# A change to a kernel

A Trainium2 kernel in raw Bass. Each change is traced through the code before it is run; then its result is given, and at the end why.

## The inputs

From the reference program:

~~~python
D_MODEL = 1024
BATCH = 1
SEQ = 512
DEPTH = 1
N_META = 16
GRID_W = 64
MLA_HEADS = 8
MLA_NOPE = 64
MLA_ROPE = 32
MLA_V = 64
MLA_QK = MLA_NOPE + MLA_ROPE
Q_LORA = 384
KV_LORA = 256
NA_HEADS = 8
NA_HEAD_DIM = 64
NA_MAX_ROWS = 8
NA_KW = 16
D_FF = 2816
Q_BLOCK = 128
ROPE_THETA = 10000.0
EPS = 1e-6
MLA_WIDTH = MLA_HEADS * MLA_V
NA_WIDTH = NA_HEADS * NA_HEAD_DIM
IN_SPLITS = (Q_LORA, KV_LORA, MLA_ROPE, NA_WIDTH, NA_WIDTH, NA_WIDTH, D_MODEL, D_MODEL)
IN_WIDTH = Q_LORA + KV_LORA + MLA_ROPE + 3 * NA_WIDTH + 2 * D_MODEL
kernel_name = 'hybrid_mla_natten_macaron_block'
_drawn_inputs = setup_inputs
def setup_inputs(seed: int = 0) -> dict:
    key = jax.random.key(seed)
    ks = jax.random.split(key, 24)
    def dense(k, shape, fan_in):
        return jax.random.normal(k, shape, jnp.float32) * fan_in ** -0.5
    def gain(k, shape):
        return 1.0 + 0.02 * jax.random.normal(k, shape, jnp.float32)
    L = DEPTH
    return {
        'x': jax.random.normal(ks[0], (BATCH, SEQ, D_MODEL), jnp.float32),
        'meta_tokens': jax.random.normal(ks[1], (N_META, D_MODEL), jnp.float32),
        'ffn1_norm': gain(ks[2], (L, D_MODEL)),
        'ffn1_w_gate': dense(ks[3], (L, D_MODEL, D_FF), D_MODEL),
        'ffn1_w_up': dense(ks[4], (L, D_MODEL, D_FF), D_MODEL),
        'ffn1_w_down': dense(ks[5], (L, D_FF, D_MODEL), D_FF),
        'mix_norm': gain(ks[6], (L, D_MODEL)),
        'w_in': dense(ks[7], (L, D_MODEL, IN_WIDTH), D_MODEL),
        'mla_q_a_norm': gain(ks[8], (L, Q_LORA)),
        'mla_w_uq': dense(ks[9], (L, Q_LORA, MLA_HEADS * MLA_QK), Q_LORA),
        'mla_kv_a_norm': gain(ks[10], (L, KV_LORA)),
        'mla_w_ukv': dense(ks[11], (L, KV_LORA, MLA_HEADS * (MLA_NOPE + MLA_V)), KV_LORA),
        'mla_q_head_norm': gain(ks[12], (L, MLA_QK)),
        'mla_k_head_norm': gain(ks[13], (L, MLA_QK)),
        'na_q_head_norm': gain(ks[14], (L, NA_HEAD_DIM)),
        'na_k_head_norm': gain(ks[15], (L, NA_HEAD_DIM)),
        'na_rel_bias': 0.02 * jax.random.normal(ks[16], (L, NA_HEADS, 2 * NA_MAX_ROWS - 1, 2 * NA_KW - 1), jnp.float32),
        'w_branch_a': dense(ks[17], (L, MLA_WIDTH, D_MODEL), MLA_WIDTH),
        'w_branch_b': dense(ks[18], (L, NA_WIDTH, D_MODEL), NA_WIDTH),
        'w_out': dense(ks[19], (L, D_MODEL, D_MODEL), D_MODEL),
        'ffn2_norm': gain(ks[20], (L, D_MODEL)),
        'ffn2_w_gate': dense(ks[21], (L, D_MODEL, D_FF), D_MODEL),
        'ffn2_w_up': dense(ks[22], (L, D_MODEL, D_FF), D_MODEL),
        'ffn2_w_down': dense(ks[23], (L, D_FF, D_MODEL), D_FF),
    }
def setup_inputs(seed=0):
    import zlib
    import numpy as np
    out = dict(_drawn_inputs(seed))
    spreads = {}
    factors = {'ffn1_norm': 6.468,
     'mix_norm': 8.0,
     'mla_q_a_norm': 8.0,
     'mla_kv_a_norm': 8.0,
     'mla_q_head_norm': 8.0,
     'mla_k_head_norm': 8.0,
     'na_q_head_norm': 8.0,
     'na_k_head_norm': 8.0,
     'na_rel_bias': 60.853,
     'ffn2_norm': 20.24}
    for name, (base, spread) in spreads.items():
        noise = np.random.default_rng([zlib.crc32(name.encode()), seed]).standard_normal(out[name].shape)
        drawn = base * np.exp(spread * noise) if base else spread * noise
        out[name] = __import__('jax').numpy.asarray(drawn.astype(out[name].dtype))
    for name, factor in factors.items():
        out[name] = (out[name] * factor).astype(out[name].dtype)
    return out
~~~

## The kernel

This version passes the check below. Parts that the changes do not touch are left out, as marked.

~~~python
from contextlib import ExitStack
import numpy as np
import concourse.bass as bass
from concourse import mybir
F32 = mybir.dt.float32
F32R = mybir.dt.float32r
BF16 = mybir.dt.bfloat16
ALU = mybir.AluOpType
ACT = mybir.ActivationFunctionType
AX = mybir.AxisListType
P = 128
D = 1024
DK = D // P
SEQ = 512
META = 16
T = SEQ + META
HALF = T // 2
# ... lines 18 to 21 left out
PIECE = 1024
SLOTS = 3
HEADS = 8
PAIRS = HEADS // 2
QK = 96
NOPE = 64
ROPE = 32
HD = 64
# ... lines 30 to 34 left out
G_FFN1, G_MIX, G_FFN2, G_QA, G_KVA, G_NAQ, G_NAK, G_MQ, G_MK = 0, 8, 16, 24, 27, 29, 30, 31, 32
C_FFN1 = 0
C_LAT = C_FFN1 + 3 * FC
C_NA = C_LAT + 6
C_V = C_NA + 3 * PAIRS
C_GATE = C_V + 1
C_OUT = C_GATE + 3 * DK
# ... lines 42 to 53 stand in the diff
T_PAIR, FILL_PAIR = 2, 3
UNITS = 10
PROB = (0, 1, 2, 0, 1, 2, 0, 1, 2, 3)
PROB_USER = ("T6", "T7", "T8p", "T0", "T1", "T2", "T3", "T4", "T5", "T9p")
PARTS = {"v": 5, "q": DK, "k": DK}
NA_KEYS = ((0, 0), (0, 2), (0, 3), (1, 4), (2, 4))
def psum_pair(name):
    return S_PAIR[name] if name in S_PAIR else T_PAIR if name[0] == "T" else FILL_PAIR
class Plan:
    def __init__(self, j, b, step, last):
        self.j, self.b = j, b
        work = [[(n, int(lo or 0), int(hi or 1)) for n, lo, hi in ((x + "::").split(":")[:3] for x in o.split())]
                for o in (step, last, DRAIN)]
        first = [w for w in work[0] if w[0][-1] != "p"]
# ... lines 68 to 73 stand in the diff
        if isinstance(i, int):
            return start + sum(n in names for step in self.jobs[:i] for n in step) + at
        per = sum(n in names for n in self.jobs[1])
        return start + sum(n in names for n in self.jobs[0]) - per + at + per * i
    def job(self, name, i):
        return self._count(self.j, i, {n for w in self.jobs for n in w}, name) + 1
    def prior(self, name, i):
        p = psum_pair(name)
        return self._count(self.b[p], i, {n for w in self.jobs for n in w if psum_pair(n) == p}, name)
    def at(self, name, i):
        return psum_pair(name), self.job(name, i), self.prior(name, i)
# ... lines 85 to 87 left out
def ds(start, n=1):
    return slice(start, start + n) if isinstance(start, int) else bass.ds(start, n)
def at_start(i):
    return isinstance(i, int) and i == 0
# ... lines 92 to 106 left out
def build(nc, weights, up_weights, xT, gains, mats, rope, mask, bias, out):
    n_pieces = weights.shape[0]
    assert n_pieces == N_PIECES
    with ExitStack() as ctx:
        def sb(name, shape, dt=F32):
            return ctx.enter_context(nc.sbuf_tensor(name, shape, dt))
        def sem(name):
            return ctx.enter_context(nc.semaphore(name))
        TILE = 4 * T
# ... lines 116 to 119 left out
        def at(name, byte, shape, dt=F32):
            return nc.alloc_sbuf_tensor_at(name, shape, dt, offset=byte)
# ... lines 122 to 155 left out
        rms = at("rms", take(TILE), [P, T])
        rstd = at("rstd", take(TILE), [P, T])
# ... lines 158 to 169 left out
        val = at("val", take(80 * P), [P, 5, 4 * P])
# ... lines 171 to 173 left out
        v_hi = at("v_hi", take(20 * P), [P, 5, P], F32R)
        v_lo = at("v_lo", take(20 * P), [P, 5, P], F32R)
# ... lines 176 to 182 left out
        m_k = at("m_k", next_at + 2 * TILE, [P, 2, T])
        na_q = at("na_q", next_at + TILE, [P, T])
        na_k = at("na_k", next_at + 3 * TILE, [P, T])
# ... lines 186 to 202 left out
        jobs = sem("pe_jobs")
        free = [sem(f"psum_free{p}") for p in range(4)]
# ... lines 205 to 218 left out
        up_split = sem("up_split")
        next_read = sem("next_read")
        lat_normed = sem("lat_normed")
        lat_hi_done = sem("lat_hi_done")
        lat_split = sem("lat_split")
        rms_read = sem("rms_read")
# ... lines 225 to 231 stand in the diff
        g_hi_done = sem("g_hi_done")
        g_split = sem("g_split")
        bias_loaded = sem("bias_loaded")
        bias_ready = sem("bias_ready")
        hid_split = sem("hid_split")
        def pair(p):
            return ps[:, 2 * p:2 * p + 2, 0:HALF]
# ... lines 239 to 244 left out
        def split_hi(c, i, left):
# ... lines 246 to 248 left out
            nc.scalar.activation(w_hi[:, s, :], w_raw[:, s, :], ACT.Copy).then_inc(hi_done, 1)
        def split_lo(c, i):
            s = c % SLOTS
            nc.vector.wait_ge(hi_done, c + 1 + 3 * i)
            nc.vector.tensor_tensor(w_lo[:, s, :], w_raw[:, s, :], w_hi[:, s, :],
                                    ALU.subtract).then_inc(lo_done, 1)
# ... lines 255 to 257 left out
        def three_passes(dst, w, r, first, last, rows=P):
# ... lines 259 to 265 left out
        def act_norm_squares(v, p, job, h_ready):
# ... lines 267 to 271 left out
            nc.scalar.wait_ge(jobs, job)
# ... lines 273 to 275 left out
        def pe_norm_sums(v, p, prior):
            wait(nc.tensor, free[p], prior)
# ... lines 278 to 283 left out
        def act_norm_hi(v):
            for m in range(DK):
                nc.scalar.wait_ge(xs_ready, DK * v + m + 1)
                nc.scalar.activation(x_hi[:, m, :], xs[:, m % 2, :], ACT.Copy).then_inc(x_hi_done, 1)
        def dve_norm(v, p, prior, g0):
            nc.vector.wait_ge(free[p], prior + 1)
            nc.vector.reciprocal(rstd[:], rms[:]).then_inc(rstd_ready, 1)
            nc.vector.wait_ge(rstd_ready, v + 1)
            for m in range(DK + 1):
                if m < DK:
                    wait(nc.vector, x_split, DK * v + m - 1)
                    nc.vector.scalar_tensor_tensor(xs[:, m % 2, :], h[:, m, :], gain[:, g0 + m:g0 + m + 1],
                                                   rstd[:], ALU.mult, ALU.mult).then_inc(xs_ready, 1)
                if m > 0:
                    nc.vector.wait_ge(x_hi_done, DK * v + m)
                    nc.vector.tensor_tensor(x_lo[:, m - 1, :], xs[:, (m - 1) % 2, :], x_hi[:, m - 1, :],
                                            ALU.subtract).then_inc(x_split, 1)
# ... lines 301 to 340 left out
        def act_ffn(c, b, j, f):
# ... lines 342 to 346 left out
            def hidden(i):
# ... lines 348 to 350 left out
                nc.scalar.activation(hid_hi[:], hid[:], ACT.Copy).then_inc(hid_hi_done, 1)
# ... lines 352 to 366 left out
        def dve_ffn(c, b, j, f):
            def up(i):
# ... lines 369 to 371 left out
                nc.vector.tensor_tensor(two(hid[:]), pair(1), two(silu[:]), ALU.mult).then_inc(free[1], 1)
            def down(i):
                for m in range(DK):
                    nc.vector.wait_ge(jobs, down_tile_job(j, m, i))
                    nc.vector.scalar_tensor_tensor(two(h[:, m, :]), pair(DOWN_PAIR[m]), 0.5, two(h[:, m, :]),
                                                   ALU.mult, ALU.add).then_inc(free[DOWN_PAIR[m]], 1)
# ... lines 378 to 391 left out
        def pool_ffn(f):
            with nc.gpsimd.Fori(0, FC) as i:
                nc.gpsimd.wait_ge(hid_hi_done, FC * f + 1 + i)
                nc.gpsimd.tensor_tensor(hid_lo[:], hid[:], hid_hi[:], ALU.subtract).then_inc(hid_split, 1)
        def ffn_h_ready(b):
            return [(free[DOWN_PAIR[m]], down_prior(b, m, FC) + 1) for m in range(DK)]
        def pe_latents(j, b):
# ... lines 399 to 407 left out
            for p, tiles, (last, prior) in ((2, range(QL), (3, b[3] + 1)), (3, range(QL, QL + KL), (1, b[1] + 2))):
                nc.tensor.wait_ge(free[last], prior)
# ... lines 410 to 415 left out
        def act_latents(j, b):
            for k in range(6):
                p = k % 4
                nc.scalar.wait_ge(jobs, j + 1 + k)
                if k == 0:
                    nc.scalar.activation(two(rot_k[NOPE:QK, :]), pair(p)[NOPE:QK], ACT.Copy,
                                         scale=gain[NOPE:QK, G_MK:G_MK + 1])
                    nc.scalar.activation(two(rot_sq[NOPE:QK, :]), pair(p)[NOPE:QK], ACT.Square).then_inc(free[p], 1)
# ... lines 424 to 427 left out
            for k, (p, width) in enumerate(((2, QL * P), (3, KL * P))):
                nc.scalar.wait_ge(jobs, j + 7 + k)
                nc.scalar.wait_ge(rms_read, k) if k else nc.scalar.wait_ge(rstd_ready, 2)
                nc.scalar.activation(two(rms[:]), pair(p), ACT.Sqrt, bias=eps[:, 0:1],
                                     scale=1.0 / width).then_inc(free[p], 1)
        def dve_latents(j, b):
            for k in range(6):
                split_lo(C_LAT + 3 + k, 0)
            for k, (p, g, tiles) in enumerate(((2, G_QA, range(QL)), (3, G_KVA, range(QL, QL + KL)))):
                nc.vector.wait_ge(free[p], b[p] + 2)
                nc.vector.reciprocal(rstd[:], rms[:]).then_inc(rms_read, 1)
                nc.vector.wait_ge(rms_read, k + 1)
                for t in tiles:
                    col = g + t - tiles[0]
                    nc.vector.scalar_tensor_tensor(lat[:, t, :], lat[:, t, :], gain[:, col:col + 1], rstd[:],
                                                   ALU.mult, ALU.mult).then_inc(lat_normed, 1)
                nc.vector.wait_ge(lat_normed, tiles[-1] + 1)
        STAT = 272
        NEXT = C_NA + 3
# ... lines 447 to 450 left out
        def pe_na_part(name, lo, hi, at, c, i):
            p, _, prior = at
            if lo == 0:
                nc.tensor.wait_ge(free[p], prior)
                if name != "st":
                    nc.tensor.wait_ge(lo_done, c + 1 + 3 * i)
            if name == "st":
                for x in range(5):
                    q0, n = block_at(x)
                    nc.tensor.matmul(ps[0:n, 2 * p, STAT + 2 * x:STAT + 2 * x + 2], sq[:, 1, q0:q0 + n],
                                     mat[:, 1, 0:P:HD], start=True, stop=True)
                for a in range(2):
                    mm = nc.tensor.matmul(pair(p)[:, a, :], mat[:, 1, :], sq[:, 0, a * HALF:(a + 1) * HALF],
                                          start=True, stop=True)
                mm.then_inc(jobs, 1)
                return
            for t in range(lo, hi):
                if name == "v":
                    q0, n = block_at(t)
                    dst = ps[0:n, 2 * p + (t == 0), P * max(t - 1, 0):P * max(t, 1)]
                    for k in range(DK):
                        mm = token_values(dst, n, q0, weight(c, k), x_tile(k), k == 0, k == DK - 1)
                else:
                    mm = three_passes(pair(p), weight(c, t), x_tile(t), t == 0, t == DK - 1)
            if hi == PARTS[name]:
                mm.then_inc(jobs, 1)
        def act_na_part(name, at, c, i, n, buffers_read):
            p, job, _ = at
            nc.scalar.wait_ge(jobs, job)
            if name == "v":
                nc.scalar.activation(val[:, 1:5, ds(P * n, P)], ps[:, 2 * p, :].rearrange("p (x f) -> p x f", f=P),
                                     ACT.Copy)
                nc.scalar.activation(val[0:META, 0, ds(P * n, P)], ps[0:META, 2 * p + 1, 0:P],
                                     ACT.Copy).then_inc(free[p], 1)
            elif name == "st":
                nc.scalar.activation(q_rms[:, 1:5, :],
                                     ps[:, 2 * p, STAT + 2:STAT + 10].rearrange("p (x e) -> p x e", e=2),
# ... lines 488 to 494 stand in the diff
            else:
                if name == "q" and buffers_read is not None:
                    nc.scalar.wait_ge(*buffers_read)
                dst, g, k = (na_q, G_NAQ, 1) if name == "q" else (na_k, G_NAK, 0)
                nc.scalar.activation(two(dst[:]), pair(p), ACT.Copy, scale=gain[:, g:g + 1])
                nc.scalar.activation(two(sq[:, k, :]), pair(p), ACT.Square).then_inc(free[p], 1)
            split_hi(c + 3, i, job)
        def dve_na_part(name, at, c, i, n):
# ... lines 503 to 514 stand in the diff
            nc.tensor.wait_ge(free[p], prior)
            if name == "V0":
                nc.tensor.wait_ge(lo_done, C_V + 1)
            if kind == "V":
                for a, x in enumerate(((0, 1), (2, 3), (4,))[e]):
                    q0, rows = block_at(x)
                    for t in range(KL):
                        mm = token_values(ps[0:rows, 2 * p + a, :], rows, q0, weight(C_V, t, 4 * P),
                                          (lat_hi[:, QL + t, :], lat_lo[:, QL + t, :]), t == 0, t == KL - 1)
            elif kind == "k":
# ... lines 525 to 530 left out
            elif kind == "q":
                for t in range(QL):
                    first = KL * P + 2 * QK * t + QK * e
                    w = [z[:, first:first + QK] for z in (up_hi, up_lo)]
                    mm = three_passes(pair(p), w, (lat_hi[:, t, :], lat_lo[:, t, :]), t == 0, t == QL - 1, QK)
            elif kind == "z":
                for x in range(5):
                    q0, rows = block_at(x)
                    nc.tensor.matmul(ps[0:rows, 2 * p, STAT + 2 * x:STAT + 2 * x + 2], sq[0:QK, 1, q0:q0 + rows],
                                     ones[0:QK, 0:2], start=True, stop=True)
# ... lines 541 to 543 left out
            else:
                src = m_q[:, e, :] if kind == "t" else rot_k
                for a in range(2):
                    mm = nc.tensor.matmul(pair(p)[0:QK, a, :], mat[NOPE:QK, 2, 0:QK],
                                          src[NOPE:QK, a * HALF:(a + 1) * HALF], start=True, stop=True)
            mm.then_inc(jobs, 1)
        def act_m_part(name, at, n, buffers_read):
            p, job, _ = at
            kind, e = name[0], int(name[1])
            if kind in "tR":
                return
            nc.scalar.wait_ge(jobs, job)
            if name == "V0":
                nc.scalar.wait_ge(na_sync.q_lo, 3 * PAIRS)
                nc.scalar.activation(val[0:META, 0, :], ps[0:META, 2 * p, :], ACT.Copy)
                nc.scalar.activation(val[:, 1, :], ps[:, 2 * p + 1, :], ACT.Copy).then_inc(free[p], 1)
            elif name == "V1":
                nc.scalar.activation(val[:, 2:4, :], ps[:, 2 * p:2 * p + 2, :], ACT.Copy).then_inc(free[p], 1)
            elif name == "V2":
                nc.scalar.activation(val[:, 4, :], ps[:, 2 * p, :], ACT.Copy).then_inc(free[p], 1)
                split_hi(C_V + 3, 0, job)
            elif kind == "k":
                nc.scalar.wait_ge(*buffers_read)
                nc.scalar.activation(m_k[NOPE:QK, e, :], rot_k[NOPE:QK, :], ACT.Copy)
                nc.scalar.activation(two(m_k[0:NOPE, e, :]), pair(p)[0:NOPE], ACT.Copy,
                                     scale=gain[0:NOPE, G_MK:G_MK + 1])
                nc.scalar.activation(two(sq[0:NOPE, 0, :]), pair(p)[0:NOPE], ACT.Square).then_inc(free[p], 1)
            elif kind == "q":
                nc.scalar.activation(two(m_q[0:QK, e, :]), pair(p)[0:QK], ACT.Copy, scale=gain[0:QK, G_MQ:G_MQ + 1])
                nc.scalar.activation(two(sq[0:QK, 1, :]), pair(p)[0:QK], ACT.Square).then_inc(free[p], 1)
            else:
# ... lines 575 to 581 stand in the diff
            rows = slice(NOPE, QK)
            nc.vector.tensor_tensor(two(rstd[rows, :]), pair(p)[rows], two(sin[rows, :]), ALU.mult).then_inc(free[p], 1)
            dve.after(nc.vector.tensor_tensor(dst, dst, cos[rows, :], ALU.mult))
            nc.vector.tensor_tensor(dst, dst, rstd[rows, :], ALU.add).then_inc(done, 1)
        def dve_m_part(name, at, n):
            p, job, prior = at
# ... lines 588 to 604 stand in the diff
        def dve_up_lo(n):
            nc.vector.wait_ge(up_hi_done, n + 1)
            nc.vector.tensor_tensor(up_lo[:], up_raw[:], up_hi[:], ALU.subtract).then_inc(up_split, 1)
        def pool_up_load(n, job):
# ... lines 609 to 628 stand in the diff
            act_up_hi(0)
        def act_rotary_squares(j_stat):
# ... lines 631 to 643 stand in the diff
            dve_turn(rot_k[NOPE:QK, :], p, rot_ready)
            nc.vector.wait_ge(rot_ready, 1)
        class Sync:
            def __init__(self, name):
                self.q_hi, self.q_lo = sem(f"{name}_split_hi"), sem(f"{name}_split_lo")
                self.bias = sem(f"{name}_exp_bias")
                self.exp = sem(f"{name}_exp")
# ... lines 651 to 653 left out
        na_sync, m_sync = Sync("na"), Sync("mla")
        def steps(eng, body):
            body(0)
            with eng.Fori(1, PAIRS - 1) as i:
                body(i)
            body(PAIRS - 1)
# ... lines 660 to 664 left out
        def splits_per_step(mla):
            return 5 if mla else 3
# ... lines 667 to 671 left out
        def pe_attention(mla, y, plan):
            def scores(u, i):
                e, x = divmod(u, 5)
                q0, n = block_at(x)
                p = S_PAIR[f"S{u}"]
                wait(nc.tensor, free[p], plan.prior(f"S{u}", i))
                if mla and x == 0:
                    nc.tensor.wait_ge(y.q_lo, 2 + 3 * e + 5 * i)
                elif u == 0:
                    nc.tensor.wait_ge(y.q_lo, 2 + 3 * i)
# ... lines 682 to 684 left out
                rows = slice(0, QK) if mla else slice(HD * e, HD * e + HD)
# ... lines 686 to 696 left out
            def transposes(name, i, step):
# ... lines 698 to 701 left out
                wait(nc.tensor, free[p], plan.prior(name, i))
# ... lines 703 to 710 left out
            def values(name, i, step):
                e = 1 if name == "PVp" else 0
                last = "T9p" if e else "T4"
                nc.tensor.wait_ge(free[psum_pair(last)], plan.prior(last, i) + 1)
                wait(nc.tensor, free[1], plan.prior(name, i))
                if not e:
                    nc.tensor.wait_ge(y.q_lo, splits_per_step(mla) * i + 3)
# ... lines 718 to 721 left out
                else:
                    groups = [(2, META, SEQ, [(0, META, SEQ)] + [
                        (1 + a, META + P * lo, P * (hi - lo)) for a, (lo, hi) in enumerate(NA_KEYS[1:])]),
                        (3, 0, META, [(0, 0, META)])]
                for bank, base, _, parts in groups:
                    for k, (a, q0, w) in enumerate(parts):
                        rows = slice(0, META if a == 0 else P)
                        hi, lo = (pm_hi[:].unsqueeze(1), pm_lo[:].unsqueeze(1)) if a == 0 else (p_hi, p_lo)
                        for t, (l, r) in enumerate(((v_hi, hi), (v_hi, lo), (v_lo, hi))):
                            mm = nc.tensor.matmul(ps[0:m, bank, q0 - base:q0 - base + w], l[rows, a, 0:m],
                                                  r[rows, max(a - 1, 0), q0:q0 + w], start=k == 0 and t == 0,
                                                  stop=k == len(parts) - 1 and t == 2)
                mm.then_inc(jobs, 1)
# ... lines 735 to 740 stand in the diff
                        transposes(name, i, before)
# ... lines 742 to 748 stand in the diff
            for name in ("T8p", "T9p"):
                transposes(name, PAIRS, PAIRS - 1)
            values("PVp", PAIRS, PAIRS - 1)
        def split_q_k(mla, e):
            if mla:
                return [(x[0:QK, e, :], m_s[k][0:QK, :], m_s[k + 1][0:QK, :]) for k, x in ((0, m_q), (2, m_k))]
            return [(x[:], na_s[k][:], na_s[k + 1][:]) for k, x in ((0, na_q), (2, na_k))]
        def next_free(mla, y, name, i):
            if not mla:
                return y.q_lo, 3 * i + 2
            return y.q_lo, 5 * i + (5 if name[-1] == "1" else 2)
        def act_attention(mla, y, plan):
            def split(e, i):
                if e:
                    nc.scalar.wait_ge(jobs, plan.job("S4", i))
# ... lines 764 to 770 stand in the diff
                    nc.scalar.activation(hi, src, ACT.Copy).then_inc(y.q_hi, 1)
            def exp(u, i):
                e, x = divmod(u, 5)
                n = block_at(x)[1]
                p = S_PAIR[f"S{u}"]
                nc.scalar.wait_ge(y.bias, UNITS * i + u + 1)
                if mla:
                    prob_free(nc.scalar, plan, u, i)
# ... lines 779 to 784 left out
            def hi_of_transposed(name, i, step):
                u = int(name[1])
                x = u % 5
                (q0, n), p = block_at(x), T_PAIR
                nc.scalar.wait_ge(jobs, plan.job(name, i))
                a, z = (0, 4) if mla else NA_KEYS[x]
                if z > a:
                    nc.scalar.activation(p_hi[:, a:z, q0:q0 + n], blocks(p, z - a, n), ACT.Copy)
                nc.scalar.activation(pm_hi[:, q0:q0 + n], ps[0:META, 2 * p + 1, 0:n],
                                     ACT.Copy).then_inc(y.p_hi, 1)
            def output(name, i, pair_no):
                e = 1 if name == "PVp" else 0
                rows = slice(HD * e, HD * e + HD)
                nc.scalar.wait_ge(jobs, plan.job(name, i))
                t = pair_no + 4 if mla else pair_no
                cuts = ((2, 0, 272), (3, 272, 256)) if mla else ((2, META, SEQ), (3, 0, META))
                for k, (bank, q0, w) in enumerate(cuts):
                    ins = nc.scalar.activation(o[rows, ds(t), q0:q0 + w].rearrange("p a t -> p (a t)"),
                                               ps[rows, bank, 0:w], ACT.Copy)
                ins.then_inc(free[1], 1)
            def step(i):
                split(0, i)
                if mla and not (isinstance(i, int) and i == PAIRS - 1):
                    act_up_hi(i + 1)
                if not mla and isinstance(i, int) and i == PAIRS - 1:
                    nc.scalar.wait_ge(rot_ready, 1)
# ... lines 811 to 831 stand in the diff
            steps(nc.scalar, step)
            hi_of_transposed("T8p", PAIRS, PAIRS - 1)
            hi_of_transposed("T9p", PAIRS, PAIRS - 1)
            output("PVp", PAIRS, PAIRS - 1)
        def prob_free(eng, plan, u, i):
            user = PROB_USER[u]
            if user in ("T6", "T7"):
                if not at_start(i):
                    eng.wait_ge(jobs, plan.job(user, i - 1))
            elif user[-1] != "p" or not at_start(i):
                eng.wait_ge(jobs, plan.job(user, i))
        def blocks(p, count, n):
            return ps[:, 2 * p, 0:P * count].rearrange("p (k q) -> p k q", q=P)[:, :, 0:n]
        def dve_attention(mla, y, plan):
            def split(e, i):
                first = splits_per_step(mla) * i + 3 * e
                for k, (src, hi, lo) in enumerate(split_q_k(mla, e)):
                    nc.vector.wait_ge(y.q_hi, first + k + 1)
                    nc.vector.tensor_tensor(lo, src, hi, ALU.subtract).then_inc(y.q_lo, 1)
            def top(u, i):
                e, x = divmod(u, 5)
                n = block_at(x)[1]
                p = S_PAIR[f"S{u}"]
                nc.vector.wait_ge(jobs, plan.job(f"S{u}", i))
                if mla:
                    dve.after(nc.vector.tensor_reduce(neg_max[0:n, u:u + 1], scores_at(mla, x, p), AX.XY, ALU.max,
                                                      negate=True))
                    nc.vector.tensor_tensor(exp_bias[0:n, u:u + 1], neg_max[0:n, u:u + 1],
                                            q_scale[0:n, x, e:e + 1], ALU.mult).then_inc(y.bias, 1)
# ... lines 861 to 863 left out
                if x == 0:
                    nc.vector.tensor_scalar(prob[0:n, PROB[u], 0:w], ps[0:n, 2 * p, 0:w], q_scale[0:n, x, e:e + 1],
                                            None, ALU.mult).then_inc(free[p], 1)
# ... lines 867 to 873 left out
                nc.vector.wait_ge(free[p], plan.prior(f"S{u}", i) + 1)
                nc.vector.tensor_reduce(neg_max[0:n, u:u + 1], prob[0:n, PROB[u], 0:w], AX.X, ALU.max,
                                        negate=True).then_inc(y.bias, 1)
            def normalise(u, i):
                x = u % 5
                n = block_at(x)[1]
                if mla:
                    nc.vector.wait_ge(free[S_PAIR[f"S{u}"]], plan.prior(f"S{u}", i) + 1)
                else:
                    nc.vector.wait_ge(y.exp, UNITS * i + u + 1)
                dve.after(nc.vector.reciprocal(exp_rec[0:n, u:u + 1], exp_sum[0:n, u:u + 1]))
                w = T if mla else na_width(x)
                nc.vector.tensor_scalar(prob[0:n, PROB[u], 0:w], prob[0:n, PROB[u], 0:w], exp_rec[0:n, u:u + 1], None,
                                        ALU.mult).then_inc(y.prob, 1)
            def lo_of_transposed(name, i, step):
                u = int(name[1])
                x = u % 5
                (q0, n), p = block_at(x), T_PAIR
                nc.vector.wait_ge(y.p_hi, UNITS * step + u + 1)
                a, z = (0, 4) if mla else NA_KEYS[x]
                if z > a:
                    nc.vector.tensor_tensor(p_lo[:, a:z, q0:q0 + n], blocks(p, z - a, n),
                                            p_hi[:, a:z, q0:q0 + n], ALU.subtract)
                nc.vector.tensor_tensor(pm_lo[:, q0:q0 + n], ps[0:META, 2 * p + 1, 0:n],
                                        pm_hi[:, q0:q0 + n], ALU.subtract).then_inc(free[p], 1)
            def step(i):
                if not at_start(i):
                    normalise(9, i - 1)
                nc.vector.reciprocal(q_scale[:], q_rms[:]).then_inc(y.scale, 1)
                nc.vector.wait_ge(y.scale, i + 1)
                split(0, i)
                if mla and not (isinstance(i, int) and i == PAIRS - 1):
                    dve_up_lo(i + 1)
                for name, lo, hi in plan.work[pair_of(i)]:
                    before = i - 1 if name[-1] == "p" else i
                    if name[0] == "S":
                        u = int(name[1])
# ... lines 911 to 929 stand in the diff
            dve.enter(per - 1, 0)
            step(0)
            dve.leave(1)
            with nc.vector.Fori(1, PAIRS - 1) as i:
                dve.enter(per, i - 1)
                step(i)
            dve.leave(PAIRS - 2)
            step(PAIRS - 1)
            normalise(9, PAIRS - 1)
            lo_of_transposed("T8p", PAIRS, PAIRS - 1)
            lo_of_transposed("T9p", PAIRS, PAIRS - 1)
        def pool_na_bias():
            def head(e, i):
                for r in range(ROWS):
                    if not (at_start(i) and e == 0):
                        if r == 0:
                            nc.gpsimd.wait_ge(bias_ready, 3 * (2 * i + e))
                    src = bias[ds(2 * i + e), :, :, (ROWS - 1 - r) * BLK:(2 * ROWS - 1 - r) * BLK]
                    nc.gpsimd.dma_start(raw_bias[BLK * r:BLK * (r + 1), :].rearrange("p (a k) -> p a k", a=3),
                                        src.rearrange("h c a k -> (h c) a k")).then_inc(bias_loaded, 16)
                if not at_start(i):
                    nc.gpsimd.wait_ge(na_sync.bias, UNITS * (i - 1) + 5 * e + 5)
                nc.gpsimd.wait_ge(bias_loaded, 16 * ROWS * (2 * i + e + 1))
                m0, b0 = 0, META
                for lo, hi in ((1, 3), (0, 3), (0, 2)):
                    w = P * (hi - lo)
                    nc.gpsimd.tensor_tensor(na_bias[:, e, b0:b0 + w], raw_bias[:, P * lo:P * hi],
                                            na_mask[:, m0:m0 + w], ALU.add).then_inc(bias_ready, 1)
                    m0, b0 = m0 + w, b0 + w + META
# ... lines 959 to 983 left out
        def act_merge(j, b):
            nc.scalar.wait_ge(free[1], b[1])
            for t in range(8):
                nc.scalar.activation(o_hi[:, t, :], o[:, t, :], ACT.Copy).then_inc(o_hi_done, 1)
            with nc.scalar.Fori(0, DK) as i:
# ... lines 989 to 994 left out
                nc.scalar.activation(g_hi[:, ds(i), :].rearrange("p a t -> p (a t)"), merged[:],
                                     ACT.Copy).then_inc(g_hi_done, 1)
                split_hi(C_GATE + 5, i, j + 4 + 4 * i)
        def dve_merge(j, b):
            for t in range(8):
                nc.vector.wait_ge(o_hi_done, t + 1)
                nc.vector.tensor_tensor(o_lo[:, t, :], o[:, t, :], o_hi[:, t, :], ALU.subtract).then_inc(o_split, 1)
            with nc.vector.Fori(0, DK) as i:
                split_lo(C_GATE + 3, i)
                split_lo(C_GATE + 4, i)
                for p, (part, gate) in enumerate(((part_a, gate_a), (part_b, gate_b))):
                    nc.vector.wait_ge(jobs, j + 3 + p + 4 * i)
                    nc.vector.wait_ge(free[p], b[p] + 1 + i)
                    nc.vector.tensor_tensor(two(part[:]), pair(2 + p), two(gate[:]), ALU.mult).then_inc(free[2 + p], 1)
# ... lines 1009 to 1012 left out
                nc.vector.tensor_tensor(g_lo[:, ds(i), :].rearrange("p a t -> p (a t)"), merged[:],
                                        g_hi[:, ds(i), :].rearrange("p a t -> p (a t)"),
                                        ALU.subtract).then_inc(g_split, 1)
# ... lines 1016 to 1036 left out
        b1, j1 = [0, 0, 1, 0], 1
# ... lines 1038 to 1049 left out
        def _(sp):
            def load_piece(c, i=0):
                s = c % SLOTS
                wait(sp, lo_done, c - 2 + 3 * i)
                sp.dma_start(w_raw[:, s, :], weights[ds(c + 3 * i)].rearrange("a p e -> (a p) e")).then_inc(loaded[s], 16)
# ... lines 1055 to 1060 left out
            sp.dma_start(cos[NOPE:QK, :], rope[0]).then_inc(load_c, 16)
            sp.dma_start(sin[NOPE:QK, :], rope[1]).then_inc(load_c, 16)
# ... lines 1063 to 1132 left out
        def _(pool):
            pool.memset(val[:, 0, :], 0.0).then_inc(pool_ready, 1)
# ... lines 1135 to 1139 left out
            for n in range(1, PAIRS):
                pool_up_load(n, na_plan.job("q1", PAIRS - 1) if n == 1 else m_plan.job("q1", n - 2))
            pool_ffn(1)
def token_order():
    real = np.arange(SEQ).reshape(8, 4, 16).transpose(1, 0, 2).reshape(-1)
    return real
def column_pieces(w):
    n = w.shape[1] // P
    return w.reshape(DK, P, n, P).transpose(2, 1, 0, 3).reshape(n, P, PIECE)
def ffn_pieces(gate, up, down):
    g, u, d = column_pieces(gate), column_pieces(up), down.reshape(FC, P, D)
# ... lines 1151 to 1154 left out
def up_pieces(a):
    uk = a["mla_w_ukv"][0].reshape(KL, P, PAIRS, 2, 2, NOPE)[:, :, :, :, 0]
    uq = a["mla_w_uq"][0].reshape(QL, P, PAIRS, 2 * QK)
    return np.ascontiguousarray(np.concatenate([
        uk.transpose(2, 1, 0, 3, 4).reshape(PAIRS, P, -1), uq.transpose(2, 1, 0, 3).reshape(PAIRS, P, -1)], 2))
def mixer_pieces(a):
    w = a["w_in"][0]
    lat, na, gates = w[:, :640], w[:, 672:2208], w[:, 2208:]
    rot = np.zeros((D, P), np.float32)
# ... lines 1164 to 1170 stand in the diff
    ab = column_pieces(np.concatenate([a["w_branch_a"][0], a["w_branch_b"][0]]))
    pieces.append(np.stack([ga, gb, ab], 1).reshape(-1, P, PIECE))
    pieces.append(column_pieces(a["w_out"][0]))
    return np.concatenate(pieces)
def gain_columns(a):
    whole = [a[n][0].reshape(-1, P) for n in ("ffn1_norm", "mix_norm", "ffn2_norm", "mla_q_a_norm", "mla_kv_a_norm")]
    heads = [np.tile(a[n][0], 2)[None] for n in ("na_q_head_norm", "na_k_head_norm")]
    heads += [np.concatenate([a[n][0], np.zeros(P - QK, np.float32)])[None] for n in ("mla_q_head_norm", "mla_k_head_norm")]
    return np.ascontiguousarray(np.concatenate(whole + heads).T)
def constant_matrices():
    m = np.zeros((P, 3, P), np.float32)
    m[:, 0] = np.eye(P)
# ... lines 1183 to 1187 left out
def rotary_tables(real):
    pos = np.concatenate([np.arange(META), META + real]).astype(np.float32)
    half = ROPE // 2
    inv = np.float32(10000.0) ** (-np.arange(half, dtype=np.float32) / half)
    angle = inv[:, None] * pos[None]
    return np.stack([np.tile(f(angle), (2, 1)) for f in (np.cos, np.sin)]).astype(np.float32)
def window_mask():
    parts = []
    for x in (1, 2, 4):
        lo, hi = NA_KEYS[x]
# ... lines 1198 to 1204 left out
def bias_diagonals(rel):
    heads, rows, reach = rel.shape
# ... lines 1207 to 1237 left out
~~~

## The check

Each version is built for the chip and then run in the instruction-level simulator with its race detector on. The run must end, and the outputs must be finite and agree with the reference within bounds. A version can fail by a data race, a semaphore race, a deadlock, NaN or inf, wrong values, a read of memory that it has not written, or a refusal by the build. The simulator fills memory that was never written with NaN and refuses most reads of bytes that still belong to an earlier tile.

## Change 1, to the kernel above

~~~diff
--- before.py
+++ after.py
@@ -42,12 +42,13 @@
 C_FFN2 = C_OUT + DK
 N_PIECES = C_FFN2 + 3 * FC
 UP_W = KL * P + QL * 2 * QK
-NA_STEP = ("v:0:1 T8p v:1:2 S0 T9p v:2:3 S1 v:3:5 PVp S2 T0 q:0:3 S3 T1 q:3:6 S4 T2 q:6:8 S5 T3 k:0:4 S6 T4 "
-           "k:4:8 S7 PV0 T5 st S8 T6 S9 T7")
-M_STEP = ("S0 T8p k0 T9p S1 q0 PVp S2 T0 z0 S3 T1 t0 S4 T2 k1 T3 S5 q1 S6 T4 z1 S7 PV0 T5 t1 S8 T6 S9 T7")
-NA_LAST = ("T8p k0 S0 T9p q0 S1 PVp S2 T0 z0 S3 T1 t0 S4 T2 V0 S5 T3 V1 S6 T4 V2 S7 PV0 T5 k1 S8 T6 q1 S9 T7 "
-           "z1 t1")
-M_LAST = "S0 T8p T9p S1 PVp S2 T0 S3 T1 S4 T2 T3 S5 S6 T4 S7 PV0 T5 S8 T6 S9 T7"
+NA_STEP = ("T8p q:0:3 S0 T9p q:3:6 S1 q:6:8 PVp S2 T0 k:0:2 S3 .v T1 k:2:4 S4 T2 k:4:6 S5 T3 k:6:8 S6 T4 "
+           "S7 PV0 st v:0:1 T5 v:1:2 S8 T6 v:2:3 .na S9 .nb T7 v:3:5")
+M_STEP = ("k0 T8p S0 T9p q0 S1 PVp z0 S2 t0 T0 S3 .v .a0 T1 .b0 S4 .s k1 T2 S5 q1 T3 S6 T4 z1 t1 S7 PV0 T5 .a1 S8 T6 .b1 "
+          "S9 T7")
+NA_LAST = ("T8p k0 S0 T9p q0 S1 PVp z0 S2 T0 t0 S3 .v .a0 T1 k1 .b0 S4 T2 q1 S5 V0 T3 z1 S6 t1 T4 .a1 S7 V1 PV0 .b1 T5 S8 V2 T6 "
+           "S9 T7")
+M_LAST = "T8p S0 T9p S1 PVp S2 T0 S3 .v T1 S4 .s T2 S5 T3 S6 T4 S7 PV0 T5 S8 T6 S9 T7"
 DRAIN = "T8p T9p PVp"
 S_PAIR = {"S0": 0, "S1": 1, "S2": 0, "PVp": 1, "S3": 0, "S4": 1, "S5": 0, "S6": 1, "S7": 0, "PV0": 1,
           "S8": 0, "S9": 1}
@@ -68,6 +69,7 @@
         self.work = [first, work[0], work[0], work[1], work[2]]
         self.jobs = [[n for n, lo, hi in w if hi == PARTS.get(n, 1) or (lo, hi) == (0, 1) and n not in PARTS]
                      for w in self.work]
+        self.jobs = [[n for n in names if n[0] != "."] for names in self.jobs]
     def _count(self, start, i, names, name):
         here = [n for n in self.jobs[i if isinstance(i, int) else 1] if n in names]
         at = here.index(name) if name in here else len([n for n in here if n in names])
@@ -225,7 +227,8 @@
         na_k_ready = sem("na_k_ready")
         rot_ready = sem("rot_ready")
         m_stat_read = sem("m_stat_read")
-        m_done = sem("m_done")
+        m_key_normed = sem("m_key_normed")
+        m_done = sem("m_query_turned")
         o_hi_done = sem("o_hi_done")
         o_split = sem("o_split")
         g_ready = sem("g_ready")
@@ -488,7 +491,7 @@
                                      ACT.Sqrt, bias=eps[:, 1:2])
                 nc.scalar.activation(q_rms[0:META, 0, :], ps[0:META, 2 * p, STAT:STAT + 2],
                                      ACT.Sqrt, bias=eps[0:META, 1:2])
-                nc.scalar.wait_ge(rms_read, 2 + n)
+                nc.scalar.wait_ge(rms_read, 2 + 2 * n)
                 nc.scalar.activation(two(rms[:]), pair(p), ACT.Sqrt, bias=eps[:, 0:1],
                                      scale=1.0 / HD).then_inc(free[p], 1)
                 return
@@ -503,12 +506,26 @@
             p, _, prior = at
             if name != "st":
                 split_lo(c + 3, i)
-                return
-            nc.vector.wait_ge(free[p], prior + 1)
-            nc.vector.reciprocal(rstd[:], rms[:]).then_inc(rms_read, 1)
-            nc.vector.wait_ge(rms_read, 3 + n)
-            nc.vector.tensor_tensor(na_k[:], na_k[:], rstd[:], ALU.mult).then_inc(na_k_ready, 1)
-            nc.vector.wait_ge(na_k_ready, n + 1)
+        def half_reciprocal(rows, second, count):
+            cols = slice(HALF * second, HALF * (second + 1))
+            nc.vector.reciprocal(rstd[rows, cols], rms[rows, cols]).then_inc(rms_read, 1)
+            if second:
+                nc.vector.wait_ge(rms_read, count)
+        def dve_na_key(at, n, second):
+            if not second:
+                nc.vector.wait_ge(free[at[0]], at[2] + 1)
+            half_reciprocal(slice(0, P), second, 2 + 2 * (n + 1))
+            if second:
+                nc.vector.tensor_tensor(na_k[:], na_k[:], rstd[:], ALU.mult).then_inc(na_k_ready, 1)
+                nc.vector.wait_ge(na_k_ready, n + 1)
+        def dve_m_key(at, n, e, second):
+            if not second:
+                nc.vector.wait_ge(free[at[0]], at[2] + 1)
+            half_reciprocal(slice(0, QK), second, 2 + 2 * PAIRS + 2 * (2 * n + e + 1))
+            if second:
+                nc.vector.tensor_tensor(m_k[0:QK, e, :], m_k[0:QK, e, :], rstd[0:QK, :],
+                                        ALU.mult).then_inc(m_key_normed, 1)
+                nc.vector.wait_ge(m_key_normed, 2 * n + e + 1)
         def pe_m_part(name, at, n):
             p, _, prior = at
             kind, e = name[0], int(name[1])
@@ -575,7 +592,7 @@
                 nc.scalar.activation(q_rms[:, 1:5, e], ps[:, 2 * p, STAT + 2:STAT + 10:2], ACT.Sqrt, bias=eps[:, 2:3])
                 nc.scalar.activation(q_rms[0:META, 0, e:e + 1], ps[0:META, 2 * p, STAT:STAT + 1], ACT.Sqrt,
                                      bias=eps[0:META, 2:3])
-                nc.scalar.wait_ge(rms_read, 2 + PAIRS + 2 * n + e)
+                nc.scalar.wait_ge(rms_read, 2 + 2 * (PAIRS + 2 * n + e))
                 nc.scalar.activation(two(rms[0:QK, :]), pair(p)[0:QK], ACT.Sqrt, bias=eps[0:QK, 0:1],
                                      scale=1.0 / QK).then_inc(free[p], 1)
         def dve_turn(dst, p, done):
@@ -588,17 +605,10 @@
             kind, e = name[0], int(name[1])
             if name == "V2":
                 split_lo(C_V + 3, 0)
-            elif kind == "z":
-                nc.vector.wait_ge(free[p], prior + 1)
-                nc.vector.reciprocal(rstd[0:QK, :], rms[0:QK, :]).then_inc(rms_read, 1)
-                nc.vector.wait_ge(rms_read, 3 + PAIRS + 2 * n + e)
-                nc.vector.tensor_tensor(m_k[0:QK, e, :], m_k[0:QK, e, :], rstd[0:QK, :],
-                                        ALU.mult).then_inc(m_done, 1)
-                nc.vector.wait_ge(m_done, 4 * n + 2 * e + 1)
             elif kind == "t":
                 nc.vector.wait_ge(jobs, job)
                 dve_turn(m_q[NOPE:QK, e, :], p, m_done)
-                nc.vector.wait_ge(m_done, 4 * n + 2 * e + 2)
+                nc.vector.wait_ge(m_done, 2 * n + e + 1)
         def act_up_hi(n):
             nc.scalar.wait_ge(up_loaded, 16 * (n + 1))
             nc.scalar.activation(up_hi[:], up_raw[:], ACT.Copy).then_inc(up_hi_done, 1)
@@ -609,20 +619,20 @@
             if n:
                 nc.gpsimd.wait_ge(jobs, job)
             nc.gpsimd.dma_start(up_raw[:], up_weights[n]).then_inc(up_loaded, 16)
-        BEGIN = ("v", "q", "k", "st")
+        BEGIN = ("q", "k", "v", "st")
         def begin_at(j, b, name):
             k = (*BEGIN, "R0").index(name)
             return k % 4, j + 1 + k, b[k % 4] + k // 4
         def pe_begin(j, b):
             for k, name in enumerate(BEGIN):
                 if name == "st":
-                    nc.tensor.wait_ge(free[2], b[2] + 1)
+                    nc.tensor.wait_ge(free[1], b[1] + 1)
                 pe_na_part(name, 0, PARTS.get(name, 1), begin_at(j, b, name), C_NA + k, 0)
             pe_m_part("R0", begin_at(j, b, "R0"), 0)
         def act_begin(j, b):
             for k, name in enumerate(BEGIN):
                 act_na_part(name, begin_at(j, b, name), C_NA + k, 0, 0, None)
-                if name == "v":
+                if name == "q":
                     for t in range(QL + KL):
                         nc.scalar.wait_ge(lat_normed, QL if t < QL else QL + KL)
                         nc.scalar.activation(lat_hi[:, t, :], lat[:, t, :], ACT.Copy).then_inc(lat_hi_done, 1)
@@ -631,13 +641,15 @@
             nc.scalar.wait_ge(jobs, j_stat)
             nc.scalar.activation(sq[NOPE:QK, 0, :], rot_sq[NOPE:QK, :], ACT.Copy)
         def dve_begin(j, b):
-            dve_na_part("v", None or (0, 0, 0), C_NA, 0, 0)
+            dve_na_part("q", begin_at(j, b, "q"), C_NA, 0, 0)
             for t in range(QL + KL):
                 nc.vector.wait_ge(lat_hi_done, t + 1)
                 nc.vector.tensor_tensor(lat_lo[:, t, :], lat[:, t, :], lat_hi[:, t, :],
                                         ALU.subtract).then_inc(lat_split, 1)
             for k, name in enumerate(BEGIN[1:], 1):
                 dve_na_part(name, begin_at(j, b, name), C_NA + k, 0, 0)
+            for second in (False, True):
+                dve_na_key(begin_at(j, b, "st"), 0, second)
             dve_up_lo(0)
             p, job, _ = begin_at(j, b, "R0")
             nc.vector.wait_ge(jobs, job)
@@ -735,6 +747,8 @@
             def step(i):
                 for name, lo, hi in plan.work[pair_of(i)]:
                     before = i - 1 if name[-1] == "p" else i
+                    if name[0] == ".":
+                        continue
                     if name[0] == "S":
                         scores(int(name[1]), i)
                     elif name[0] == "T":
@@ -742,7 +756,7 @@
                     elif name[:2] == "PV":
                         values(name, i, before)
                     elif name in ("v", "q", "k", "st"):
-                        pe_na_part(name, lo, hi, plan.at(name, i), NEXT + ("v", "q", "k", "st").index(name), i)
+                        pe_na_part(name, lo, hi, plan.at(name, i), NEXT + "qkvs".index(name[0]), i)
                     else:
                         pe_m_part(name, plan.at(name, i), i + 1 if mla else 0)
             steps(nc.tensor, step)
@@ -764,7 +778,8 @@
                 elif not at_start(i):
                     nc.scalar.wait_ge(jobs, plan.job("S9", i - 1))
                 if mla:
-                    nc.scalar.wait_ge(m_done, 4 * i + 2 * e + 2)
+                    nc.scalar.wait_ge(m_key_normed, 2 * i + e + 1)
+                    nc.scalar.wait_ge(m_done, 2 * i + e + 1)
                 else:
                     nc.scalar.wait_ge(na_k_ready, i + 1)
                 for src, hi, _ in split_q_k(mla, e):
@@ -811,21 +826,23 @@
                     act_rotary_squares(plan.job("st", PAIRS - 2))
                 for name, lo, hi in plan.work[pair_of(i)]:
                     before = i - 1 if name[-1] == "p" else i
-                    if name[0] == "S":
+                    if name == ".v":
+                        if not at_start(i):
+                            nc.scalar.wait_ge(jobs, plan.job("PVp", i))
+                        nc.scalar.activation(v_hi[:], val[:, :, ds(P * i, P)], ACT.Copy).then_inc(y.q_hi, 1)
+                    elif name == ".s":
+                        split(1, i)
+                    elif name[0] == ".":
+                        continue
+                    elif name[0] == "S":
                         exp(int(name[1]), i)
-                        if name == "S3":
-                            if not at_start(i):
-                                nc.scalar.wait_ge(jobs, plan.job("PVp", i))
-                            nc.scalar.activation(v_hi[:], val[:, :, ds(P * i, P)], ACT.Copy).then_inc(y.q_hi, 1)
-                        if name == "S4" and mla:
-                            split(1, i)
                     elif name[0] == "T":
                         hi_of_transposed(name, i, before)
                     elif name[:2] == "PV":
                         output(name, i, before)
                     elif name in ("v", "q", "k", "st"):
                         if name == "st" or hi == PARTS[name]:
-                            act_na_part(name, plan.at(name, i), NEXT + ("v", "q", "k", "st").index(name), i, i + 1,
+                            act_na_part(name, plan.at(name, i), NEXT + "qkvs".index(name[0]), i, i + 1,
                                         next_free(mla, y, name, i))
                     else:
                         act_m_part(name, plan.at(name, i), i + 1 if mla else 0, next_free(mla, y, name, i))
@@ -911,19 +928,23 @@
                         top(u, i)
                         if u > 0:
                             normalise(u - 1, i)
-                        if u == 3:
-                            nc.vector.wait_ge(y.q_hi, splits_per_step(mla) * i + 3)
-                            nc.vector.tensor_tensor(v_lo[:], val[:, :, ds(P * i, P)], v_hi[:],
-                                                    ALU.subtract).then_inc(y.q_lo, 1)
-                        if u == 4 and mla:
-                            split(1, i)
+                    elif name == ".v":
+                        nc.vector.wait_ge(y.q_hi, splits_per_step(mla) * i + 3)
+                        nc.vector.tensor_tensor(v_lo[:], val[:, :, ds(P * i, P)], v_hi[:],
+                                                ALU.subtract).then_inc(y.q_lo, 1)
+                    elif name == ".s":
+                        split(1, i)
+                    elif name in (".na", ".nb"):
+                        dve_na_key(plan.at("st", i), i + 1, name == ".nb")
+                    elif name[0] == ".":
+                        dve_m_key(plan.at("z" + name[2], i), i + 1 if mla else 0, int(name[2]), name[1] == "b")
                     elif name[0] == "T":
                         lo_of_transposed(name, i, before)
                     elif name[:2] == "PV":
                         continue
                     elif name in ("v", "q", "k", "st"):
                         if name == "st" or hi == PARTS[name]:
-                            dve_na_part(name, plan.at(name, i), NEXT + ("v", "q", "k", "st").index(name), i, i + 1)
+                            dve_na_part(name, plan.at(name, i), NEXT + "qkvs".index(name[0]), i, i + 1)
                     else:
                         dve_m_part(name, plan.at(name, i), i + 1 if mla else 0)
             per = 2 * UNITS + 2 if mla else UNITS
@@ -1164,7 +1185,7 @@
     rot[:, NOPE:QK] = w[:, 640:672]
     pieces = [column_pieces(rot), column_pieces(lat)]
     q, k, v = (column_pieces(na[:, 512 * n:512 * n + 512]) for n in range(3))
-    pieces.append(np.stack([v, q, k], 1).reshape(-1, P, PIECE))
+    pieces.append(np.stack([q, k, v], 1).reshape(-1, P, PIECE))
     ukv = a["mla_w_ukv"][0].reshape(KL, P, HEADS, 2, NOPE)
     pieces.append(ukv[:, :, :, 1].transpose(1, 0, 2, 3).reshape(1, P, PIECE))
     ga, gb = column_pieces(gates[:, :D]), column_pieces(gates[:, D:])
~~~

### Trace

1. Hunks in order.
   - Step strings: NA runs q, k, st, v. T8p moves before S0. New markers are `.v .s .na .nb .a0 .b0 .a1 .b1`.
   - Plan drops dot names from `jobs`.
   - `m_done` splits into `m_key_normed` and `m_query_turned`.
   - `rms_read` thresholds double.
   - The key norm becomes `dve_na_key`/`dve_m_key`, with reciprocal halves on `rms`/`rstd`.
   - The z branch leaves `dve_m_part`.
   - BEGIN becomes q, k, v, st, with `st` waiting on free[1]. lat_hi/lat_lo follow q.
   - PE skips dots, and the weight index is `"qkvs"`.
   - ACT `split` waits on two semaphores.
   - ACT and DVE bodies dispatch on the dots.
   - Host pieces are stacked q, k, v.

2. Does the parser count the markers? ".v" + "::" gives (".v",0,1). It enters `jobs` by `(lo, hi) == (0, 1)` and is removed by `n[0] != "."`. No marker ends in "p", so `first` keeps them all. "v:0:1" has hi 1, not 5, and "v" is in PARTS, so v counts once, at v:3:5. PE increments there too (`hi == PARTS[name]`). Job order T7, v matches the issue order.

3. Pair totals. NA_STEP has q, k, st, v on pair 3: 4, as before. NA_LAST has k0 q0 z0 t0 k1 q1 V0 z1 t1 V1 V2: 11, as before. M_STEP has 8, as before. The later bases `b` and `j` hold.

4. Weights. Begin uses C_NA+0,1,2 for q, k, v. Step i uses C_NA+3+{0,1,2}+3i, and the host stack agrees. `split_hi(c + 3, i, job)` for q at i=2 is C_NA+3+3+6 = C_NA+12 = C_V. k and v then give C_V+1 and C_V+2, and V2 gives C_V+3. `hi_done`/`lo_done` stay in piece order, because q, k, v finish in that order on PE, ACT and DVE. V0's `lo_done, C_V + 1` is met by q's split in step 2.

5. Begin PSUM: q 0, k 1, v 2, st 3, R0 0. st reads sq[:,1] (q) and sq[:,0] (k). ACT is strict FIFO and k's Square increments free[1], so `wait_ge(free[1], b[1] + 1)` covers both.
   Can na_q, written now before the latent split, overwrite a live tile? Its neighbours' layout is left out. ACT has already waited for job j+8, so PE is finished with the latent squares. In the old code nothing held ACT's na_q write behind DVE's lat_lo reads either. An overlap with `lat` would have been a race there, so the passing check speaks against one.

6. rms_read. The latents give 2. Begin st waits 2+0, the halves make 3 and 4, and the wait is 2+2(1)=4. Step i=0 st (n=1) waits 4 and its key waits 6. At i=2, n=3: 8, then 10. MLA z0 with n=0 waits 2+2·4=10 and its key waits 12; z1 waits 12, its key 14. The last, n=3 e=1, waits 2+2·11=24 and its key 26. Every number agrees.

7. Halves: HALF=264, columns 0:264 and 264:528, all of T. The second-half wait covers both increments before the multiply reads rstd. Does anything write rstd between .a and .b? In M_STEP it is `.a0 T1 .b0` and `.a1 T6 S8`-type work. Correction: the text is `T5 .a1 S8 T6 .b1`, and none of these touches rstd. In NA_LAST `.a0 T1 k1 .b0` and `.a1 S7 V1 PV0 .b1`, DVE does nothing for k1 or V1. The turns t0 and t1 lie before .a0 and .a1, and each ends with a wait on `m_done`, so rstd has been read. R0's turn follows the begin key's `na_k_ready` wait.

8. Is rms protected from the next z? z1 on ACT waits for z0's two halves. In NA, st waits for the previous key. Could that hang? M_STEP: DVE .a0 waits free[3]≥prior(z0)+1. ACT z0 needs only the previous step's .b1, which is earlier on DVE. t1 on DVE needs PE t1, which needs ACT z1, which needs .b0, also earlier on DVE. In NA_STEP .na needs ACT st, which sits before T5 in ACT's list, and PE st needs only k freed. The chain ends.

9. ACT `split(e,i)` waits m_key_normed 2i+e+1 and m_done 2i+e+1. Keys and turns for pair 0 come in NA_LAST with n=0: totals 1, 2. M step 0 adds n=1: 3, 4. Step 2 adds n=3: 7, 8. Split(0,3) waits 7, split(1,3) waits 8. Good. An early pass of `.s` on a larger total is harmless, since pair i's keys are already counted.

10. q_hi/q_lo order. MLA step: split(0) 2, `.v` 3, `.s` 5, the same on ACT and DVE, in M_STEP and M_LAST. k1 stands after `.s` and waits 5i+5, so m_k[:,1] is not overwritten early. In NA_LAST k1 lands on m_k[:,1], which is na_k's address (next_at+3·TILE). It waits 3·3+2=11, after split(0,3).

11. q_rms is read at each step's start. st/z0 write it after exp S7 or S1, whose y.bias wait follows the scale reciprocal on DVE. The next read follows `.na`, or .a1's wait on free[3], so the lost wait in the old z/st branch has a successor.

12. sq. z1 in NA_LAST now follows V0. PE waits for V0's free[3], and ACT frees V0 after q1's Square. t1 follows z1. In NA_STEP, PE st waits for k's free[3], after q and k on ACT.

13. val. v writes columns P(i+1) at the end of step i, and `.v` reads pair i+1 in the next step after S3. DVE reads after q_hi. V0 overwrites val after `.v`, with `q_lo, 3 * PAIRS`=12 covering DVE's v_lo. PSUM: v:0:1 goes to bank 7 and the others to bank 6. Each group starts and stops within one t, so no open group loses its bits.

14. Transposes and prob slots. S3 needs T0, S4 T1, S5 T2, S6 T3, S7 T4, S8 T5, S2 T8p, S9 T9p. All four strings put each T first. T8p before S0 needs normalise(8), done at the previous S9. T9p needs normalise(9), at DVE's step start. M_STEP's leading k0 needs the new up weights, split by ACT and DVE at step start with no need of PE's k0. PVp follows T9p and precedes T0. PV0 follows T4 and precedes T5, so p_hi is not overwritten under a read.

15. `dve.after` counts. Two turns, ten tops and ten normalises remain per MLA step, so `per`=22. NA stays 10. The new key code does not use the counter, and its own waits cover its read-after-writes.

16. Weighing. No fault was found. The riskiest new access is the DVE multiply reading rstd after two separated half writes, closed by `nc.vector.wait_ge(rms_read, count)`. Left-out lines (a possible other use of m_done, memory layout) leave some doubt. The forecast is a pass.

Verdict before the run: it passes the check (chance of passing: 87 in 100).

### Result

The version passed the check.

## Why change 1 passed

A near version deadlocked:

~~~text
DeadlockException: Deadlock detected!
simulate(): machine quiescent with 17 timeline(s) still parked — deadlock:
  core 0 I-1474: parked on SemWait { wait: SyncWait { sync_type: semaphore, id: 118, ant_name: Some("psum_free3"), wait_mode: sem_ge_imm, wait_value: Some(72), wait_reg: None }, receive_overhead_ns: 12 }
  core 0 I-4793: parked on SemWait { wait: SyncWait { sync_type: semaphore, id: 154, ant_name: Some("na_exp_bias"), wait_mode: sem_ge_imm, wait_value: Some(8), wait_reg: None }, receive_overhead_ns: 8 }
[cut]
~~~

From that version to this one:

~~~diff
--- before.py
+++ after.py
@@ -44,5 +44,5 @@
 UP_W = KL * P + QL * 2 * QK
 NA_STEP = ("T8p q:0:3 S0 T9p q:3:6 S1 q:6:8 PVp S2 T0 k:0:2 S3 .v T1 k:2:4 S4 T2 k:4:6 S5 T3 k:6:8 S6 T4 "
-           "v:0:1 S7 PV0 T5 st v:1:2 S8 T6 v:2:3 .na S9 .nb T7 v:3:5")
+           "S7 PV0 st v:0:1 T5 v:1:2 S8 T6 v:2:3 .na S9 .nb T7 v:3:5")
 M_STEP = ("k0 T8p S0 T9p q0 S1 PVp z0 S2 t0 T0 S3 .v .a0 T1 .b0 S4 .s k1 T2 S5 q1 T3 S6 T4 z1 t1 S7 PV0 T5 .a1 S8 T6 .b1 "
           "S9 T7")
~~~

The riskiest place is the order of `st` and the split job `v` in `NA_STEP`, since both use PSUM pair 3. `Plan` counts `v` as a job only at `v:3:5` (`hi == PARTS.get(n, 1)`). The PE, however, waits for the pair at the first part: `if lo == 0: nc.tensor.wait_ge(free[p], prior)`. So `prior` for `v` includes the release of every pair-3 job listed before `v:3:5`, `st` among them.

The near version wrote `v:0:1 S7 PV0 T5 st v:1:2`. There `v:0:1` waits for a release that ACT gives only after the PE has run `st`, and `st` stands behind that wait on the PE's own stream.

The message fits. I-1474 is parked on `psum_free3` at 72, likely this PE wait. I-4793 is parked on `na_exp_bias` at 8, which is `UNITS * i + u + 1` = 10·0 + 7 + 1: likely the exp of S7 in the first NA step, whose scores follow `v:0:1`.

The passing string, `S7 PV0 st v:0:1 T5`, issues `st` first. Its wait on pair 3 needs only k's release, and ACT can then free the pair while the PE waits at `v:0:1`. The deciding rule comes from the code: a split job's wait must not count a release from a job issued after its first part.

The trace in hindsight. The forecast was right. No step on which the verdict rests is false. Step 1 says that T8p moves before S0, which holds only for `M_STEP` and `M_LAST`: in the two NA strings it already stood before S0. Steps 2, 3 and 8 come nearest to the deciding point: step 2 places v's count at `v:3:5`, step 3 gives the pair-3 order q, k, st, v, and step 8 finds that PE `st` needs only k freed. None of them sets v's `prior`, which includes st's release, against the wait at `lo == 0` in `v:0:1`, so the hazard of the near version was never named. Step 8 looked for a hang only around `rms` and `rstd`. Step 5 rested on the left-out layout and on the old code having passed. The result shows no race there in the simulator, and that any unseen use of `m_done` did no harm there. A chip was not run.

To carry over. When a job is split into parts that are interleaved with other jobs of the same PSUM pair, check that the wait at its first part counts only releases of jobs issued before that part, although the plan lists the job at its last part.
